# A change to a kernel

A Trainium2 kernel in raw Bass. Each change is traced through the code before it is run; then its result is given, and at the end why.

## The inputs

From the reference program:

~~~python
D_MODEL = 1024
BATCH = 1
SEQ = 1024
DEPTH = 1
N_MIXERS = 2
N_SB_LAYERS = (DEPTH + N_MIXERS - 1) // N_MIXERS
N_NSA_LAYERS = DEPTH // N_MIXERS
N_HEADS = 16
HEAD_DIM = 64
MIX_WIDTH = N_HEADS * HEAD_DIM
N_KV_HEADS = 4
GROUP = N_HEADS // N_KV_HEADS
SB_IN = 3 * MIX_WIDTH
NSA_IN = MIX_WIDTH + 6 * N_KV_HEADS * HEAD_DIM + 3 * N_HEADS
D_FF = ((8 * D_MODEL + 2) // 3 + 255) // 256 * 256
PLE_DIM = 256
Q_BLOCK = 128
REL_BUCKETS = 32
REL_MAX_DIST = 128
CMP_LEN = 32
CMP_STRIDE = 16
CMP_HIDDEN = 256
SEL_LEN = 64
SEL_TOPK = 16
WINDOW = 512
FORCED_SCORE = 100.0
EPS = 1e-6
_first_inputs = first_inputs
_narrow_inputs = first_inputs
EXPAND = 2
D_INNER = EXPAND * D_MODEL
D_CONV = D_INNER // 2
D_RET = D_INNER - D_CONV
RET_HEADS = 4
RET_QK_DIM = 256
RET_V_DIM = D_RET // RET_HEADS
CONV_WIDTH = 31
CHUNK = 128
ROPE_BASE = 10000.0
NORM_EPS = 1e-6
N_IN = 3 * D_CONV + 2 * RET_HEADS * RET_QK_DIM + 2 * D_RET
_first_inputs_2 = second_inputs
CHUNK_3 = 64
def setup_inputs(seed=0):
    out = dict(first_inputs(seed))
    for name, value in second_inputs(seed + 1).items():
        if name != "x":
            out[name + "_2"] = value
    for name, value in third_inputs(seed + 2).items():
        if name != "x":
            out[name + "_3"] = value
    return out
def setup_inputs(seed=0):
    import zlib
    import numpy as np
    out = dict(_drawn_inputs(seed))
    spreads = {}
    factors = {'conv_b_3': 2.71, 'ple_norm_w_3': 4.004}
    for name, (base, spread) in spreads.items():
        noise = np.random.default_rng([zlib.crc32(name.encode()), seed]).standard_normal(out[name].shape)
        drawn = base * np.exp(spread * noise) if base else spread * noise
        out[name] = __import__('jax').numpy.asarray(drawn.astype(out[name].dtype))
    for name, factor in factors.items():
        out[name] = (out[name] * factor).astype(out[name].dtype)
    return out
~~~

## The kernel

This version passes the check below. Parts that the changes do not touch are left out, as marked.

~~~python
from contextlib import ExitStack
import numpy as np
import concourse.bass as bass
from concourse import mybir
P = 128
D = 1024
KT = D // P
T = 1024
HALF = T // 2
F32 = mybir.dt.float32
F32R = mybir.dt.float32r
ACT = mybir.ActivationFunctionType
# ... lines 13 to 22 left out
CHUNKS = T // P
# ... lines 24 to 32 left out
SSD_HEADS, SSD_P, SSD_GROUPS, SSD_N = 16, 64, 4, 128
SSD_TAPS = 4
XBC_FIRST = 6
PHASES = [
# ... lines 37 to 42 left out
    ("ssd_out", 4, 2, 4), ("glu", 1, 16, 80),
# ... lines 44 to 132 left out
for _name in ("gate1", "s5_u", "xbc_first", "s5_z", "ssd_z", "xbc", "z_last", "ssd_out", "gate3"):
# ... lines 134 to 182 left out
class Count:
# ... lines 184 to 187 left out
    def value(self, more=0):
        return self.b + more if self.i is None else self.i * self.c + (self.b + more)
    def double(self, more=0):
        return 2 * self.b + more if self.i is None else self.i * (2 * self.c) + (2 * self.b + more)
    def half(self, more=0):
        if self.i is None:
# ... lines 194 to 200 left out
def build(nc, ins, out, last=None):
# ... lines 202 to 206 left out
    with ctx:
        sems = {}
        def S(name):
            if name not in sems:
                sems[name] = ctx.enter_context(nc.semaphore(name))
            return sems[name]
# ... lines 213 to 227 left out
        dt = sb("dt", [P, CHUNKS, SSD_HEADS])
        da = sb("da", [P, CHUNKS, SSD_HEADS])
        msum = sb("msum", [P, 2 * P])
        with ExitStack() as st:
            rv = sb("rv", [P, 6, CHUNKS], F32, st)
            gs = sb("gs", [P, 2, 2, KT], F32, st)
            gg = sb("gg", [P, KT], F32, st)
            vm = sb("vm", [P, CHUNKS], F32, st)
        dtmp = sb("dtmp", [P, CHUNKS, SSD_HEADS])
# ... lines 237 to 258 left out
        with ExitStack() as st:
# ... lines 260 to 262 left out
            vtok = sb("vtok", [P, 2, CHUNKS, 2 * P], F32, st)
# ... lines 264 to 295 left out
        with ExitStack() as st:
# ... lines 297 to 299 left out
            vt = sb("vt", [P, CHUNKS, 2 * P], F32, st)
# ... lines 301 to 310 left out
            cv = sb("cv", [P, KT, T], F32, st)
            yh = sb("yh", [P, 4, T], F32R, st)
            yl = sb("yl", [P, 4, T], F32R, st)
            yt = sb("yt", [P, 2, HALF], F32, st)
        with ExitStack() as st:
            spill = sb("spill", [P, 2, T], F32, st)
            xc = sb("xc", [P, 2, T + 16], F32, st)
            s5t = sb("s5t", [P, 2, 4, S5_TAU, S5_H], F32, st)
            pb = sb("pb", [P, 2, 4, S5_TAU, S5_H], F32, st)
            w1 = sb("w1", [P, 2, 2, 4, P], F32, st)
            dt_rows = w1[0:SSD_HEADS, 0, :, :, :].rearrange("p c q n -> p (c q n)")
            w3 = sb("w3", [P, 2, 8, S5_TAU, S5_H], F32, st)
            s5q = sb("s5q", [P, 2, S5_PAIRS, S5_RUN], F32, st)
            gm = sb("gm", [P, 8, S5_H], F32, st)
            b0 = sb("b0", [P, 2, 4, S5_H], F32, st)
            bm = sb("bm", [P, 2, 4, S5_H], F32, st)
            bc = sb("bc", [P, KT, 4, 4, S5_H], F32, st)
            u5 = sb("u5", [P, S5_GROUPS, S5_BLOCKS], F32, st)
            dec = sb("dec", [P, 3, CHUNKS, SSD_HEADS], F32, st)
        s5 = h[:, :, :].rearrange("p k t -> p (k t)").rearrange("p (c q b) -> p c q b", c=2, q=S5_PAIRS)
        with ExitStack() as st:
            f = sb("f", [P, 2, 16, P], F32, st)
            zf = sb("zf", [P, 2, KT, P], F32, st)
            xt = sb("xt", [P, D], F32, st)
            bt = sb("bt", [P, SSD_GROUPS * P], F32, st)
            xd = sb("xd", [P, D], F32, st)
            xe = sb("xe", [P, D], F32, st)
            csb = sb("csb", [P, SSD_HEADS, P], F32, st)
            lt = sb("lt", [P, SSD_HEADS, P], F32, st)
            z_tiles = [xd, xe]
            sm = sb("sm", [P, SSD_GROUPS, P], F32, st)
            state = sb("state", [P, D], F32, st)
            ys = sb("ys", [P, D], F32, st)
            dd = sb("dd", [P, KT, P], F32, st)
            gz = sb("gz", [P, D], F32, st)
            sq2 = sb("sq2", [P, D], F32, st)
        with ExitStack() as st:
            y5 = sb("y5", [P, 2, T], F32, st)
            yg = sb("yg", [P, 2, T], F32, st)
            y5h = sb("y5h", [P, KT, T], F32R, st)
            y5l = sb("y5l", [P, KT, T], F32R, st)
        with ExitStack() as st:
            z5 = sb("z5", [P, 2, T], F32, st)
            sig5 = sb("sig5", [P, 2, HALF], F32, st)
            vt5 = sb("vt5", [P, 2, HALF], F32, st)
        vh, vl = xh[:, 0:4, :], xl[:, 0:4, :]
        gate_spill = dram("gate_spill", [2, KT, P, T])
        conv_spill = dram("conv_spill", [KT, P, T])
        spills = dram("spills", [3 * KT + 16, P, T])
        y_spill = dram("y_spill", [D, S5_TAU, S5_BLOCKS])
        cs_rows = dram("cs_rows", [P, P])
        h_spill = dram("h_spill", [P, KT, T])
# ... lines 363 to 368 stand in the diff
            return Count(None, c, b) if isinstance(i, int) else Count(i, c, b)
        def turns(eng, n):
            yield 0
            with eng.Fori(1, n) as i:
                yield i
        STEPS = 8 * PAIRS
        def width(g):
            return (g % 8 + 1) * P
        def parts(g):
            return range(1 if width(g) <= HALF else 2)
        def part_width(g, c):
            return min(HALF, width(g) - c * HALF)
        def parts_before(g, c=0):
            return sum(2 * len(parts(s)) for s in range(g)) + 2 * c
        def xbc_unit(e):
            return units("xbc_first") + 2 * e if e < XBC_FIRST else units("xbc") + 2 * (e - XBC_FIRST)
        def xbc_panel(e):
            return panels("xbc_first") + e if e < XBC_FIRST else panels("xbc") + (e - XBC_FIRST)
        def turn_unit(name, kind, i):
            return units(name) + TURN_UNIT[kind, i]
        def ret_unit(kind, hd):
            return units("ret") + RET_UNIT[kind, hd]
        def ret_panel(kind, hd):
            return panels("ret") + RET_PANEL[kind, hd]
        def a_unit(key):
            return units("attn") + ATTN_UNIT[key]
        def a_panel(key):
            return panels("attn") + ATTN_PANEL[key[:2]]
        def evicted(eng, unit):
            eng.wait_ge(S(f"bank_free{unit.b % 2}"), unit.half(1))
        def produced(eng, unit):
            eng.wait_ge(S("unit_done"), unit.value(1))
        def all_evicted(eng, name):
            for b in range(2):
                eng.wait_ge(S(f"bank_free{b}"), (UNIT0[name] + TURNS[name] * UNITS[name]) // 2)
        @block.sync
        def _(sp):
            for s in range(2):
                sp.dma_start(raw[:, s].rearrange("p k n -> p (k n)"), wstream[s]).then_inc(S(f"panel_in{s}"), 16)
            def stream(first, last):
                with sp.Fori(first // 2, last // 2) as i:
                    for s in range(2):
                        sp.wait_ge(S("panel_split"), i * 4 + (2 * s - 2))
                        sp.dma_start(raw[:, s].rearrange("p k n -> p (k n)"), wstream[i * 2 + s]).then_inc(
                            S(f"panel_in{s}"), 16)
            def stream_one(q):
                sp.wait_ge(S("panel_split"), split_count(q - 2, 1))
                sp.dma_start(raw[:, q % 2].rearrange("p k n -> p (k n)"), wstream[q]).then_inc(
                    S(f"panel_in{q % 2}"), 16)
            def stream_around(first, last):
                for p in SPLIT_TOGETHER:
                    if p + 4 <= last:
# ... lines 421 to 428 left out
            else:
# ... lines 430 to 442 left out
                        sp.dma_start(u5[tau * S5_H:(tau + 1) * S5_H, :, :], u_channels[:, :, tau, :]
                                     ).then_inc(S("u5_in"), 16)
                    stream_one(q)
                q2 = PANEL0["ssd_out"] + 2
                stream(q1 + 6, q2)
                for c in range(CHUNKS):
                    if c:
                        sp.wait_ge(S("lt_spans"), 4 * c)
                    else:
                        sp.wait_ge(S("cs_stored"), 16)
                        sp.wait_ge(S("pc_ready"), KT)
                    sp.dma_start(csb[:, :, :].rearrange("p h t -> p (h t)"),
                                 cs_rows.rearrange("(c h) t -> c (h t)", c=CHUNKS)[c:c + 1].broadcast_to(
                                     [P, SSD_HEADS * P])).then_inc(S("csb_in"), 16)
                    for m in range(2 if c == 0 else 0):
                        sp.wait_ge(S(f"spilled{m}"), 16 * 19)
                    if c >= 2:
                        sp.wait_ge(S("gz_ready"), c - 1)
                    t = slice(c * P, (c + 1) * P)
                    sp.dma_start(f[:, c % 2], spills[3 * KT:3 * KT + 16, :, t].rearrange("k p t -> p k t")
                                 ).then_inc(S(f"f_in{c % 2}"), 16)
                    for m in range(2 if c == 0 else 0):
                        sp.wait_ge(S(f"spilled{m}"), 16 * 20)
                    sp.dma_start(zf[:, c % 2], spills[2 * KT:3 * KT, :, t].rearrange("k p t -> p k t")
                                 ).then_inc(S(f"z_in{c % 2}"), 16)
                    if c == 1:
                        sp.wait_ge(S("s5_added"), KT)
                        for tau in range(S5_TAU):
                            sp.dma_start(y_spill.rearrange("(g h) t b -> h g t b", h=S5_H)[:, D // S5_H - 8:, tau, :],
                                         u5[tau * S5_H:(tau + 1) * S5_H, D // S5_H - 8:, :]).then_inc(S("y_last"), 16)
                stream(q2, n_panels)
            sp.wait_ge(S("stored"), 128)
        @block.gpsimd
        def _(pool):
            nc.gpsimd.memset(eps[:, :], EPS).then_inc(S("eps"), 1)
            def split(panel, freed, back, gains=None, halves=range(2)):
                slot = panel.b % 2
                pool.wait_ge(S(f"panel_in{slot}"), panel.half(1) * 16)
                if gains is not None:
                    pool.wait_ge(S("setup"), 32)
                    nc.gpsimd.tensor_tensor(raw[:, slot], raw[:, slot],
                                            col(gains, 0, KT).unsqueeze(2).broadcast_to([P, KT, P]), ALU.mult
                                            ).then_inc(S("panel_weighed"), 1)
                if gains is not None:
                    pool.wait_ge(S("panel_weighed"), Count(panel.i, panel.c, panel.b - PANEL0["ssd_out"]).value(1))
                for part in halves:
                    k = slice(part * SLABS, (part + 1) * SLABS)
                    if freed is not None and part == 0:
                        pool.wait_ge(S("unit_half"), freed.value(-back))
                    if freed is not None and part == 1:
                        pool.wait_ge(S("unit_done"), freed.value())
                    nc.gpsimd.tensor_copy(wh[:, slot, k], raw[:, slot, k]).then_inc(S("panel_high"), 1)
# ... lines 495 to 500 stand in the diff
                    for m in range(PANELS[name]):
                        if PANEL0[name] + m in SPLIT_TOGETHER:
                            order[m:m + 2] = [(m, [0]), (m + 1, [0])]
                            order[m + 2:m + 2] = [(m, [1]), (m + 1, [1])]
                for m, halves in order:
# ... lines 506 to 511 stand in the diff
                return PANEL_UNITS[name][m]
            before = [(None, 0), (None, 0)]
            for name in run:
                n, dp = TURNS[name], PANELS[name]
                assert dp % 2 == 0 and PANEL0[name] % 2 == 0
                turn(name, None, before)
                if n > 1:
                    for i in range(1, n):
                        last = None if i == 1 else i - 1
                        turn(name, i, [(units(name, i) + (freed_after(name, last, dp - 2 + m) - UNITS[name]),
                                        PANEL_BACK[name][dp - 2 + m]) for m in range(2)])
                before = [(units(name) + ((n - 1) * UNITS[name] + PANEL_UNITS[name][dp - 2 + m]),
                           PANEL_BACK[name][dp - 2 + m]) for m in range(2)]
        @block.tensor
        def _(pe):
            def mm3(o, lh, ll, rh, rl, start, stop, signal_half=False, shared=False):
                mm = nc.tensor.matmul(o, lh, rh, start=start, stop=False, skip_group_check=shared)
                if signal_half:
                    mm.then_inc(S("unit_half"), 1)
                nc.tensor.matmul(o, lh, rl, start=False, stop=False, skip_group_check=shared)
                return nc.tensor.matmul(o, ll, rh, start=False, stop=stop, skip_group_check=shared)
            def v_unit(unit, panel, u):
                bank_free(unit)
                for half in range(2):
                    split_done(panel + 1, half)
                    for q in range(2):
                        t = slice((2 * u + q) * P, (2 * u + q + 1) * P)
                        for k in range(half * SLABS, (half + 1) * SLABS):
                            mm = mm3(banks[u % 2][:, q * 256:(q + 1) * 256], xh[:, k, t], xl[:, k, t],
                                     wh[:, :, k, :], wl[:, :, k, :], q == 0 and k == 0, k == KT - 1, shared=True)
                    mm.then_inc(S("unit_done" if half else "unit_half"), 1)
            def bank_free(unit):
                if unit.i is not None or unit.b >= 2:
                    pe.wait_ge(S(f"bank_free{unit.b % 2}"), unit.half())
            def split_done(panel, part):
                pe.wait_ge(S("panel_split"), split_count(panel.b, part) if panel.i is None else panel.double(part + 1))
            def tile(unit, slot, slabs, rhs, between=None, split=None, panel=None):
                for th in range(2):
                    if th and between is not None:
                        between()
                    bank_free(unit + th)
                    for n, (slab, (rh, rl)) in enumerate(zip(slabs, rhs)):
                        if panel is not None and th == 0 and slab % SLABS == 0:
                            split_done(panel, slab // SLABS)
                        if split is not None:
                            pe.wait_ge(S("norm_low"), SPLIT0[split] + th * KT + n + 1)
                        t = slice(th * HALF, (th + 1) * HALF)
                        mm = mm3(banks[th][:, :], wh[:, slot, slab, :], wl[:, slot, slab, :],
                                 rh[:, t], rl[:, t], n == 0, n == len(slabs) - 1)
                        if n == len(slabs) // 2 - 1:
                            mm.then_inc(S("unit_half"), 1)
                    mm.then_inc(S("unit_done"), 1)
# ... lines 564 to 652 left out
            def norm_sum(name, k):
# ... lines 654 to 668 left out
                for a, (x, weights, to) in enumerate(parts):
                    sums = banks[4][:, to].rearrange("p (n c) -> p n c", c=KT)
                    for c in range(CHUNKS):
# ... lines 672 to 675 left out
            def norm_spread(name, row, bank, sem):
                pe.wait_ge(S("norm_inv"), SECOND_NO[name] + 1)
                for c in range(CHUNKS):
                    mm = nc.tensor.matmul(banks[bank + c // 4][:, c % 4 * P:(c % 4 + 1) * P],
                                          rv[:, row, c:c + 1].broadcast_to([P, P]), M["ident"], start=True, stop=True)
# ... lines 681 to 686 left out
            def out_two(unit, panel, high, low, norm=None, second=None, sums_at=None):
                for n in range(KT):
                    if norm is not None and sums_at is None and n >= 3:
                        norm_sum(norm, n - 3)
                    if norm is not None and n == sums_at:
# ... lines 692 to 805 left out
            if "ffn_first" in run:
# ... lines 807 to 809 left out
                def hidden(unit, panel, split=None):
                    if split is not None:
                        first_pair(unit, panel, split)
                    for m in range(2 if split is not None else 0, 4):
# ... lines 814 to 961 left out
            def hidden_and_out(name, high, low, sem, norm, in_high=xh, in_low=xl, split=None):
                for kind, i in TURN_ORDER:
                    unit, panel = turn_unit(name, kind, i), panels(name) + TURN_PANEL[kind, i]
                    if kind == "in":
                        if split is not None and i == 0:
# ... lines 967 to 979 left out
            if "s5_u" in run:
# ... lines 981 to 1001 left out
                def dt_turn():
                    for th in range(2):
                        evicted(pe, units("dt") + th)
                    for c in range(CHUNKS):
                        mm = nc.tensor.transpose(banks[2][:, c * SSD_HEADS:(c + 1) * SSD_HEADS],
                                                 dt_rows[:, c * P:(c + 1) * P], M["ident"][0:SSD_HEADS, 0:SSD_HEADS])
                    mm.then_inc(S("dt_step"), 1)
                def dec_sum():
                    pe.wait_ge(S("da_ready"), 1)
                    for r, name in enumerate(("upto", "after", "ones")):
                        mm = nc.tensor.matmul(banks[3][:, r * P:(r + 1) * P], M[name],
                                              da[:, :, :].rearrange("p c h -> p (c h)"), start=True, stop=True)
                    mm.then_inc(S("dec_sum"), 1)
                def cs_turn():
                    pe.wait_ge(S("cs_kept"), 1)
                    nc.tensor.transpose(banks[2][:, 0:P], dtmp[:, :, :].rearrange("p c h -> p (c h)"), M["ident"]
                                        ).then_inc(S("dec_sum"), 1)
                def within_xbc(e):
                    n = S5_OUT_AFTER.get(e - 2)
                    if n is not None:
                        s5_outputs(n)
                    if e == DT_TURN:
                        dt_turn()
                    if e == DEC_SUM:
                        dec_sum()
                for e in range(XBC_FIRST, 16):
                    tile_x(xbc_unit(e), xbc_panel(e), between=lambda: within_xbc(e))
                for m in range(2):
                    def within_z():
                        if m == 0:
                            cs_turn()
                        s5_outputs(6 + m)
                    tile_x(units("z_last") + 2 * m, panels("z_last") + m, between=within_z)
            def ssd_turn_x(c):
                pe.wait_ge(S(f"f_in{c % 2}"), (c // 2 + 1) * 16)
                if c:
                    pe.wait_ge(S("xt_ready"), c)
                for q in range(8):
                    mm = nc.tensor.transpose(banks[q // 4][:, q % 4 * P:(q % 4 + 1) * P], f[:, c % 2, q, :], M["ident"])
                mm.then_inc(S("x_turned"), 1)
            def ssd_turn_b(c):
                if c:
                    pe.wait_ge(S("state_ready"), c + 1)
                for q in range(SSD_GROUPS):
                    mm = nc.tensor.transpose(banks[6][:, q * P:(q + 1) * P], f[:, c % 2, 8 + q, :], M["ident"])
                mm.then_inc(S("b_turned"), 1)
            def ssd_scores(c):
                for g in range(SSD_GROUPS):
                    mm = nc.tensor.matmul(banks[4][:, g * P:(g + 1) * P], f[:, c % 2, 8 + g, :], f[:, c % 2, 12 + g, :],
                                          start=True, stop=True)
                mm.then_inc(S("bc_done"), 1)
            def ssd_direct(c):
                if c:
                    pe.wait_ge(S("gz_ready"), c)
                else:
                    pe.wait_ge(S("dd_ready"), 1)
                for q in range(KT):
                    nc.tensor.matmul(banks[2 + q // 4][:, q % 4 * P:(q % 4 + 1) * P], f[:, c % 2, q, :], dd[:, q, :],
                                     start=q % 4 == 0, stop=False, skip_group_check=True)
            def ssd_intra(c):
                for hd in range(SSD_HEADS):
                    if hd % 4 == 0:
                        pe.wait_ge(S("w_masked"), 4 * c + hd // 4 + 1)
                    mm = nc.tensor.matmul(banks[2 + hd // 8][:, hd % 8 * SSD_P:(hd % 8 + 1) * SSD_P], lt[:, hd, :],
                                          xd[:, hd * SSD_P:(hd + 1) * SSD_P], start=False, stop=True,
                                          skip_group_check=True)
                mm.then_inc(S("intra_done"), 1)
            def ssd_inter(c):
                pe.wait_ge(S("state_ready"), c + 1)
                pe.wait_ge(S("sm_ready"), c + 1)
                for g in range(SSD_GROUPS):
                    mm = nc.tensor.matmul(banks[4 + g // 2][:, g % 2 * 256:(g % 2 + 1) * 256], f[:, c % 2, 12 + g, :],
                                          state[:, g * 256:(g + 1) * 256], start=True, stop=True)
                mm.then_inc(S("inter_done"), 1)
            def ssd_new(c):
                pe.wait_ge(S("xe_ready"), c + 1)
                pe.wait_ge(S("bt_ready"), c + 1)
                if c:
                    pe.wait_ge(S("gn_ready"), c)
                for g in range(SSD_GROUPS):
                    mm = nc.tensor.matmul(banks[6 + g // 2][:, g % 2 * 256:(g % 2 + 1) * 256],
                                          bt[:, g * P:(g + 1) * P], xe[:, g * 256:(g + 1) * 256],
                                          start=True, stop=True)
                mm.then_inc(S("new_done"), 1)
            def ssd_turn_y(c):
                pe.wait_ge(S("ys_ready"), c + 1)
                for q in range(8):
                    mm = nc.tensor.transpose(banks[2 + q // 4][:, q % 4 * P:(q % 4 + 1) * P],
                                             ys[:, q * P:(q + 1) * P], M["ident"])
                mm.then_inc(S("y_turned"), 1)
            def ssd_sums(c):
                pe.wait_ge(S("state_ready"), c + 2)
                pe.wait_ge(S("ssd_square"), c + 1)
                for m in range(2):
                    mm = nc.tensor.matmul(banks[7][:, :], M["ones"],
                                          sq2[:, :].rearrange("p (g m t) -> p g m t", g=SSD_GROUPS, m=2)[:, :, m, :],
                                          start=m == 0, stop=m == 1)
                mm.then_inc(S("ssd_sum"), 1)
            def ssd_out_half(m, th):
                bank_free(units("ssd_out") + pair_unit(m, th))
                t = slice(th * HALF, (th + 1) * HALF)
                for k in range(KT):
                    mm = mm3(banks[m][:, :], wh[:, m, k, :], wl[:, m, k, :], xh[:, k, t], xl[:, k, t], k == 0, k == KT - 1)
                    if k == SLABS - 1:
                        mm.then_inc(S("unit_half"), 1)
                mm.then_inc(S("unit_done"), 1)
            if "ssd_out" in run:
                all_evicted(pe, "z_last")
                pe.wait_ge(S("dec_ready"), 1)
                ssd_turn_x(0)
                pe.wait_ge(S("s5_added"), KT)
                ssd_scores(0)
                ssd_turn_b(0)
                ssd_direct(0)
                for c in range(CHUNKS):
# ... lines 1117 to 1121 left out
                    if c + 1 < CHUNKS:
                        ssd_turn_x(c + 1)
                    ssd_turn_y(c)
                    if c + 1 < CHUNKS:
# ... lines 1126 to 1128 left out
                split_done(panels("ssd_out") + 1, 1)
                pe.wait_ge(S("ssd_low"), CHUNKS // 2)
                ssd_out_half(0, 0)
                ssd_sums(CHUNKS - 1)
                ssd_out_half(1, 0)
                pe.wait_ge(S("ssd_low"), CHUNKS)
                for m in range(2):
                    ssd_out_half(m, 1)
                with pe.Fori(1, TURNS["ssd_out"]) as i:
                    for m in range(2):
                        tile_x(units("ssd_out", i) + 2 * m, panels("ssd_out", i) + m)
# ... lines 1140 to 1146 left out
        def _(act):
# ... lines 1148 to 1155 left out
            def norm_square(name, k, src=h, tile=None):
                tile = k if tile is None else tile
# ... lines 1158 to 1167 left out
            def norm_root(name):
# ... lines 1169 to 1179 left out
                A(rv[:, 0, :], banks[4][:, 0:CHUNKS], ACT.Sqrt, bias=eps[:, 0:1], scale=1.0 / D
# ... lines 1181 to 1391 left out
            def ret_v(hd, half, unit=None):
                for u in (2 * half, 2 * half + 1) if unit is None else (2 * half + unit,):
# ... lines 1394 to 1519 left out
            if "s5_u" in run:
# ... lines 1521 to 1640 left out
                A(dec[:, :, :, :].rearrange("p r c h -> p (r c h)"), banks[3][:, 0:3 * P], ACT.Exp
                  ).then_inc(S("dec_ready"), 1)
            def ssd_take_x(c):
                act.wait_ge(S("x_turned"), c + 1)
                if c:
                    act.wait_ge(S("xd_ready"), c)
                for q in range(2):
                    mm = A(xt[:, q * 512:(q + 1) * 512], banks[q][:, :], ACT.Copy)
                mm.then_inc(S("xt_ready"), 1)
            def ssd_exp(c):
                if c == 0:
                    act.wait_ge(S("y_stored"), (KT - 1) * S5_TAU * 16)
                else:
                    act.wait_ge(S("intra_done"), c)
# ... lines 1655 to 1663 left out
            def ssd_take_b(c):
                act.wait_ge(S("b_turned"), c + 1)
                if c:
                    act.wait_ge(S("new_done"), c)
# ... lines 1668 to 1683 left out
            if "ssd_out" in run:
# ... lines 1685 to 1689 left out
                for c in range(CHUNKS):
                    if c + 1 < CHUNKS:
# ... lines 1692 to 1697 left out
            if "glu" in run:
                act.wait_ge(S("ssd_low"), CHUNKS)
# ... lines 1700 to 1718 left out
                all_evicted(act, "ssd_out")
# ... lines 1720 to 1755 left out
        def _(dve):
# ... lines 1757 to 1779 left out
            def norm_inverse(name):
# ... lines 1781 to 1784 left out
                V.tensor_tensor(rv[:, 2, :], rv[:, 2, :], banks[4][:, KT:KT + CHUNKS], ALU.mult
# ... lines 1786 to 1832 left out
            def add_tiles(unit, gates=None, half_way=None, norm=None, then=None):
                for n in range(KT):
                    if n == KT // 2 and half_way is not None:
                        half_way()
                    for th in range(2):
                        t = slice(th * HALF, (th + 1) * HALF)
                        produced(dve, unit + (2 * n + th))
                        if gates is None:
# ... lines 1841 to 1845 left out
                    if norm is not None and n:
                        norm_add(norm, n - 1)
                    if then is not None:
# ... lines 1849 to 1953 left out
            if "ffn_first" in run:
# ... lines 1955 to 1961 left out
                def hidden(unit, gh_before, parity, first=False):
                    for m in range(2):
                        paired = first and m == 0
                        for th in range(2):
                            if paired and th == 0:
                                continue
                            if m or unit.i is not None:
# ... lines 1969 to 2120 left out
            def shift_values(hd, u):
                v, mean = vt[:, 2 * u:2 * u + 2, :], vm[:, 2 * u:2 * u + 2]
                dve.wait_ge(S("v_centered"), 8 * hd + 2 * u + 1)
                V.scalar_tensor_tensor(v, mean.unsqueeze(2).broadcast_to([P, 2, RET_DIM]), -1.0 / RET_DIM, v, ALU.mult,
# ... lines 2125 to 2246 left out
            if "s5_u" in run:
# ... lines 2248 to 2255 left out
                def powers(n, first):
                    r = []
                    for c in range(2):
                        q = s5p[:, c, first:first + S5_TAU, 4 * n:4 * n + 4]
                        q = q if first else q[:, ::-1]
                        r.append(q.rearrange("p a q -> p q a").unsqueeze(3).broadcast_to([P, 4, S5_TAU, S5_H]))
                    return r
                def over_tau(t):
                    return [x.unsqueeze(2).broadcast_to([P, 4, S5_TAU, S5_H]) for x in t]
                def s5_kernel(n):
                    if n:
                        dve.wait_ge(S("gm_done"), n)
                    q = [s5c[:, c, 4 * n:4 * n + 4].unsqueeze(2).broadcast_to([P, 4, S5_H]) for c in range(2)]
# ... lines 2269 to 2307 left out
                def within_run(j):
                    shape = [P, 2, S5_PAIRS, S5_RUNS]
                    a = [powers_a[:, c, :, 0:1].unsqueeze(1).broadcast_to(shape) for c in range(2)]
                    advance(runs[:, :, :, :, j], runs[:, :, :, :, j - 1], a, shape)
                def next_run(g):
                    shape = [P, 2, S5_PAIRS, S5_RUN]
                    a = [powers_a[:, c].unsqueeze(1).broadcast_to(shape) for c in range(2)]
                    advance(runs[:, :, :, g, :], runs[:, :, :, g - 1, S5_RUN - 1:S5_RUN].broadcast_to(shape), a, shape,
# ... lines 2316 to 2318 left out
                while m < S5_RUN:
                    last_ = [s5q[:, c, :, m - 1:m].broadcast_to([P, S5_PAIRS, m]) for c in range(2)]
                    tmp = [t[:, 0:S5_PAIRS * m].rearrange("p (q j) -> p q j", j=m) for t in flat5]
                    complex_product(link, [s5q[:, c, :, m:2 * m] for c in range(2)],
                                    [s5q[:, c, :, 0:m] for c in range(2)], last_, tmp)
                    m *= 2
                dve.wait_ge(S("bc_in"), 16)
                s5_kernel(0)
                def xbc_taps(e):
                    m = e % 2
                    dve.wait_ge(S("x_first"), e + 1)
                    for k in range(1, SSD_TAPS):
                        w = col("conv_w_3", e * SSD_TAPS + k)
                        o, a_in = spill[:, m, :], xc[:, m, k:k + T]
                        if k > 1:
                            dve.wait_ge(S("x_step"), 2 * e + k - 1)
                        V.scalar_tensor_tensor(o, a_in, w, o, ALU.mult, ALU.add).then_inc(
                            S("x_step" if k < SSD_TAPS - 1 else "xo_ready"), 1)
                def step_widths():
                    dve.wait_ge(S("dt_step"), 6)
                    V.scalar_tensor_tensor(dt[:, :, :], dt[:, :, :], 0.0, dtmp[:, :, :], ALU.max, ALU.add
                                           ).then_inc(S("dt_step"), 1)
                    dve.wait_ge(S("dt_step"), 7)
                    V.scalar_tensor_tensor(da[:, :, :], dt[:, :, :], -1.0,
                                           expA[:, :].unsqueeze(1).broadcast_to([P, CHUNKS, SSD_HEADS]), ALU.mult,
                                           ALU.mult).then_inc(S("da_ready"), 1)
                dve.wait_ge(S("zeroed"), 3)
                for e in range(XBC_FIRST):
                    xbc_taps(e)
                for n in range(KT):
                    if n + 1 < KT:
                        s5_kernel(n + 1)
                    if n:
                        s5_local(n - 1)
                s5_local(KT - 1)
                s5_product(0)
                dve.wait_ge(S("s5_stored"), KT)
                link(V.tensor_copy(powers_a, s5q[:, :, :, :]))
                for j in range(1, S5_RUN):
                    within_run(j)
                for g in range(1, 4):
                    next_run(g)
                for e in range(XBC_FIRST, 16):
                    xbc_taps(e)
                    if e < XBC_FIRST + 2:
                        for g in range(2):
                            next_run(4 + 2 * (e - XBC_FIRST) + g)
                    if e in S5_ADD_AFTER:
                        s5_add(S5_ADD_AFTER[e])
                    if S5_OUT_AFTER.get(e):
                        s5_product(S5_OUT_AFTER[e])
                    if e == DT_TURN:
                        dve.wait_ge(S("dt_step"), 1)
                        V.tensor_tensor(dt[:, :, :], banks[2][:, 0:P].rearrange("p (c h) -> p c h", h=SSD_HEADS),
                                        col("dt_bias_3", 0, 16).unsqueeze(1).broadcast_to([P, CHUNKS, SSD_HEADS]), ALU.add
                                        ).then_inc(S("dt_step"), 1)
# ... lines 2375 to 2403 stand in the diff
                                M["upto"].unsqueeze(1).broadcast_to([P, SSD_GROUPS, P]), ALU.mult
                                ).then_inc(S("sm_ready"), 1)
            def ssd_weights(c):
                dve.wait_ge(S("sm_ready"), c + 1)
                for g in range(SSD_GROUPS):
                    dve.wait_ge(S("lt_ready"), 4 * c + g + 1)
                    l4 = lt[:, 4 * g:4 * g + 4, :]
                    V.tensor_tensor(l4, l4, sm[:, g, :].unsqueeze(1).broadcast_to([P, 4, P]), ALU.mult
                                    ).then_inc(S("w_masked"), 1)
            def ssd_output(c):
                dve.wait_ge(S("inter_done"), c + 1)
                if c:
                    dve.wait_ge(S("y_turned"), c)
                for q in range(2):
                    mm = V.tensor_tensor(heads(ys, q), banks[4 + q][:, :].rearrange("p (h d) -> p h d", d=SSD_P),
                                         per_head(dec[:, 0, c, :], q), ALU.mult)
                link(mm)
                dve.wait_ge(S("intra_done"), c + 1)
                for q in range(2):
                    y = ys[:, q * 512:(q + 1) * 512]
                    mm = V.tensor_tensor(y, y, banks[2 + q][:, :], ALU.add)
                mm.then_inc(S("ys_ready"), 1)
            def ssd_state(c):
                for q in range(2):
                    mm = V.tensor_tensor(heads(state, q), heads(state, q), per_head(dec[:, 2, c, :], q), ALU.mult)
                link(mm)
                dve.wait_ge(S("new_done"), c + 1)
                for q in range(2):
                    y = state[:, q * 512:(q + 1) * 512]
                    mm = V.tensor_tensor(y, y, banks[6 + q][:, :], ALU.add)
                mm.then_inc(S("state_ready"), 1)
            gz8 = gz[:, :].rearrange("p (k t) -> p k t", t=P)
            gz4 = gz[:, :].rearrange("p (g m t) -> p g m t", g=SSD_GROUPS, t=P)
            def ssd_gate(c):
                dve.wait_ge(S("y_turned"), c + 1)
                dve.wait_ge(S(f"z_in{c % 2}"), (c // 2 + 1) * 16)
                if c:
                    dve.wait_ge(S("ssd_low"), c)
                for q in range(2):
                    mm = V.tensor_tensor(gz[:, q * 512:(q + 1) * 512], zf[:, c % 2, 4 * q:4 * q + 4, :].rearrange(
                        "p k t -> p (k t)"), banks[2 + q][:, :], ALU.mult)
                mm.then_inc(S("gz_ready"), 1)
            def ssd_scale(c):
                dve.wait_ge(S("rs_ready"), c + 1)
                V.tensor_tensor(gz4, gz4, banks[7][:, :].rearrange("p (g t) -> p g t", t=P).unsqueeze(2).broadcast_to(
                    [P, SSD_GROUPS, 2, P]), ALU.mult).then_inc(S("gn_ready"), 1)
            def ssd_low(c):
                t = slice(c * P, (c + 1) * P)
# ... lines 2452 to 2459 stand in the diff
                V.tensor_tensor(dd[:, :, :], M["ident"].unsqueeze(1).broadcast_to([P, KT, P]),
                                col("ssd_D_3", 0, KT).unsqueeze(2).broadcast_to([P, KT, P]), ALU.mult
                                ).then_inc(S("dd_ready"), 1)
                dve.wait_ge(S("state_ready"), 1)
                ssd_weights(0)
                for c in range(CHUNKS):
                    ssd_output(c)
# ... lines 2467 to 2479 stand in the diff
                dve.wait_ge(S("h_moved"), 32)
                for k in range(KT):
                    for u in (2 * k, 2 * k + 1):
                        m, th = pair_tile(u, k < 2)
                        t = slice(th * HALF, (th + 1) * HALF)
                        produced(dve, units("ssd_out") + u)
                        TT(h[:, m, t], banks[u % 2][:, :], h[:, m, t], ALU.add).then_inc(S(f"bank_free{u % 2}"), 1)
                    dve.wait_ge(S("yg_high"), k + 1)
                    TT(y5l[:, k, :], yg[:, k % 2, :], y5h[:, k, :].bitcast(F32), ALU.subtract
                       ).then_inc(S("yg_low"), 1)
                def glu_low(i, m):
                    for th in range(2):
                        t, y = slice(th * HALF, (th + 1) * HALF), 2 * (i % 2) + m
                        dve.wait_ge(S("vh_ready"), 4 * i + 2 * m + th + 1)
                        TT(vl[:, y, t], vt5[:, th, :], vh[:, y, t].bitcast(F32), ALU.subtract
                           ).then_inc(S("vl_ready"), 1)
                for kind, i in TURN_ORDER:
                    unit = turn_unit("glu", kind, i)
                    if kind == "out":
                        add_tiles(unit, half_way=(lambda: side_low(2)) if i == 3 else None,
                                  norm="ple3" if i == 3 else None,
                                  then=lambda n: glu_low(i + 1, 1) if n == 0 and i < 3 else None)
                        continue
                    dve.wait_ge(S("z5_in"), 16 * (i + 1))
                    for m in range(2):
                        for th in range(2):
                            e, t = 4 * i + 2 * m + th, slice(th * HALF, (th + 1) * HALF)
                            v = vt5[:, th, :]
                            if e >= 2:
                                dve.wait_ge(S("vl_ready"), e - 1)
                            link(TT(v, y5h[:, 2 * i + m, t].bitcast(F32), y5l[:, 2 * i + m, t].bitcast(F32), ALU.add))
                            evicted(dve, unit + (2 * m + th))
                            link(TT(v, v, sig5[:, th, :], ALU.mult))
                            TT(v, v, z5[:, m, t], ALU.mult).then_inc(S("v_ready"), 1)
                        if m == 0 or i == 0:
                            glu_low(i, m)
                norm_split("ple3", gain("ple_norm_w_3"))
            if "gate3" in run:
                gate_add("gate3", 1, "last_final")
                dve.wait_ge(S("norm_spread"), 2 * INV0["last_final"] + 2)
                for k in range(KT):
                    for th in range(2):
                        t = slice(th * HALF, (th + 1) * HALF)
                        V.scalar_tensor_tensor(h[:, k, t], h[:, k, t], col("final_norm_w_3", k), banks[2 + th][:, :],
                                               ALU.mult, ALU.mult).then_inc(S("h_final"), 1)
def lay_out(a):
    def tiles(w):
        k, n = w.shape
        return w.reshape(k // P, P, n // P, P).transpose(2, 1, 0, 3)
    def slabs(w):
        k, n = w.shape
        return w.reshape(k // P, P, n // P, P).transpose(0, 2, 1, 3)
# ... lines 2532 to 2585 left out
    for name, (c, n) in COLS.items():
# ... lines 2587 to 2592 left out
        elif name == "ssd_D_3":
            cols[:, c:c + n] = np.repeat(w.reshape(-1), SSD_P).reshape(n, P).T
        elif name in ("dt_bias_3", "A_log_3"):
            cols[:, c:c + n] = np.broadcast_to(w.reshape(1, n), (P, n))
# ... lines 2597 to 2608 left out
    dt = np.broadcast_to(a["s5_log_dt_3"][0][:, None], (S5_GROUPS, S5_N))
# ... lines 2610 to 2641 left out
~~~

## The check

Each version is built for the chip and then run in the instruction-level simulator with its race detector on. The run must end, and the outputs must be finite and agree with the reference within bounds. A version can fail by a data race, a semaphore race, a deadlock, NaN or inf, wrong values, a read of memory that it has not written, or a refusal by the build. The simulator fills memory that was never written with NaN and refuses most reads of bytes that still belong to an earlier tile.

## Change 1, to the kernel above

~~~diff
--- before.py
+++ after.py
@@ -363,6 +363,10 @@
         wstream = ins["wstream"]
         block = ctx.enter_context(nc.Block())
         cs_turned = msum[:, 0:P]
+        def heads(t, q):
+            return t[:, q * 512:(q + 1) * 512].rearrange("p (h d) -> p h d", d=SSD_P)
+        def per_head(t, q):
+            return t[:, 8 * q:8 * q + 8].unsqueeze(2).broadcast_to([P, 8, SSD_P])
         def settled(eng):
             eng.wait_ge(S("setup"), 32)
         def at(i, c, b):
@@ -495,6 +499,25 @@
                     pool.wait_ge(S("panel_high"), split_count(panel.b, part) if panel.i is None else panel.double(part + 1))
                     nc.gpsimd.tensor_tensor(wl[:, slot, k], raw[:, slot, k], wh[:, slot, k].bitcast(F32),
                                             ALU.subtract).then_inc(S("panel_split"), 1)
+            def ssd_weigh_x(c):
+                pool.wait_ge(S("xt_ready"), c + 1)
+                if c:
+                    pool.wait_ge(S("intra_done"), c)
+                else:
+                    pool.wait_ge(S("spilled0"), 16 * 20)
+                for q in range(2):
+                    mm = nc.gpsimd.tensor_tensor(heads(xd, q), heads(xt, q), per_head(dt[:, c, :], q), ALU.mult)
+                mm.then_inc(S("xd_ready"), 1)
+            def ssd_decay_x(c):
+                pool.wait_ge(S("xd_ready"), c + 1)
+                pool.wait_ge(S("dec_ready"), 1)
+                if c:
+                    pool.wait_ge(S("new_done"), c)
+                else:
+                    pool.wait_ge(S("spilled1"), 16 * 20)
+                for q in range(2):
+                    mm = nc.gpsimd.tensor_tensor(heads(xe, q), heads(xd, q), per_head(dec[:, 1, c, :], q), ALU.mult)
+                mm.then_inc(S("xe_ready"), 1)
             def turn(name, i, before):
                 order = [(m, range(2)) for m in range(PANELS[name])]
                 if i is None:
@@ -506,6 +529,10 @@
                     freed, back = before[m] if m < 2 else (units(name, i) + freed_after(name, i, m - 2),
                                                            PANEL_BACK[name][m - 2])
                     split(panels(name, i) + m, freed, back, "ssd_norm_w_3" if name == "ssd_out" else None, halves)
+                if name == "ssd_out" and i is None:
+                    for c in range(CHUNKS):
+                        ssd_weigh_x(c)
+                        ssd_decay_x(c)
             def freed_after(name, i, m):
                 if i is None and m < 2 and name in ("ffn_first", "conv", "pw", "s5_u", "ssd_out"):
                     return FIRST_FREED[m]
@@ -2375,29 +2402,6 @@
                     if e == DT_DECAY:
                         step_widths()
                 s5_add(7)
-            def heads(t, q):
-                return t[:, q * 512:(q + 1) * 512].rearrange("p (h d) -> p h d", d=SSD_P)
-            def per_head(t, q):
-                return t[:, 8 * q:8 * q + 8].unsqueeze(2).broadcast_to([P, 8, SSD_P])
-            def ssd_weigh_x(c):
-                dve.wait_ge(S("xt_ready"), c + 1)
-                if c:
-                    dve.wait_ge(S("intra_done"), c)
-                else:
-                    dve.wait_ge(S("spilled0"), 16 * 20)
-                for q in range(2):
-                    mm = V.tensor_tensor(heads(xd, q), heads(xt, q), per_head(dt[:, c, :], q), ALU.mult)
-                mm.then_inc(S("xd_ready"), 1)
-            def ssd_decay_x(c):
-                dve.wait_ge(S("xd_ready"), c + 1)
-                dve.wait_ge(S("dec_ready"), 1)
-                if c:
-                    dve.wait_ge(S("new_done"), c)
-                else:
-                    dve.wait_ge(S("spilled1"), 16 * 20)
-                for q in range(2):
-                    mm = V.tensor_tensor(heads(xe, q), heads(xd, q), per_head(dec[:, 1, c, :], q), ALU.mult)
-                mm.then_inc(S("xe_ready"), 1)
             def ssd_mask(c):
                 dve.wait_ge(S("bc_done"), c + 1)
                 V.tensor_tensor(sm[:, :, :], banks[4][:, :].rearrange("p (g t) -> p g t", t=P),
@@ -2452,8 +2456,6 @@
                 dve.wait_ge(S("ssd_high"), c + 1)
                 V.tensor_tensor(xl[:, :, t], gz8, xh[:, :, t].bitcast(F32), ALU.subtract).then_inc(S("ssd_low"), 1)
             if "ssd_out" in run:
-                ssd_weigh_x(0)
-                ssd_decay_x(0)
                 ssd_mask(0)
                 dve.wait_ge(S("y_stored"), (KT - 1) * S5_TAU * 16)
                 V.memset(state[:, :], 0.0).then_inc(S("state_ready"), 1)
@@ -2467,13 +2469,10 @@
                     ssd_state(c)
                     if c:
                         ssd_low(c - 1)
-                    if c + 1 < CHUNKS:
-                        ssd_weigh_x(c + 1)
                     ssd_gate(c)
                     if c + 1 < CHUNKS:
                         ssd_mask(c + 1)
                         ssd_weights(c + 1)
-                        ssd_decay_x(c + 1)
                     ssd_scale(c)
                 ssd_low(CHUNKS - 1)
             if "glu" in run:
~~~

### Trace

1. Hunks in order.
 - `heads` and `per_head` move out to the enclosing scope; only views, no memory.
 - The gpsimd block gains `ssd_weigh_x` (reads xt, dt; writes xd; waits xt_ready, intra_done or spilled0; raises xd_ready) and `ssd_decay_x` (reads xd, dec; writes xe; waits xd_ready, dec_ready, new_done or spilled1; raises xe_ready).
 - `turn` runs both for the 8 chunks after the splits of `ssd_out` with `i is None`.
 - The vector definitions and their calls for chunk 0, `ssd_weigh_x(c + 1)` and `ssd_decay_x(c + 1)` go away, with their waits.

2. Legality. xd, xt, xe, dt and dec all come from `sb(...)`, so Pool reads no PSUM. Each half is [128, 8, 64] by [128, 8, 1 broadcast]; 8 x 64 = 512 columns, and q = 0, 1 covers 1024. The passing Pool code already multiplies by an `unsqueeze(2).broadcast_to` operand. `heads` remains visible to `ssd_output` and `ssd_state` through the enclosing scope. Legal, and there is no new allocation.

3. Is dt finished before Pool reads it at c = 0? The vector engine writes it in `step_widths`, then waits `dt_step` 7 and raises `da_ready`. PE `dec_sum` waits `da_ready`; the scalar engine raises `dec_ready` on the Exp of bank 3. PE waits `dec_ready` before `ssd_turn_x(0)`, which raises x_turned; `ssd_take_x(0)` then raises xt_ready to 1, on which Pool waits. dt is ordered, and dec by Pool's own `dec_ready` wait.

4. Pool's own dependence. `ssd_decay_x(c)` reads what `ssd_weigh_x(c)` wrote and waits `xd_ready >= c + 1`: 1, 4 and 8 at c = 0, 3 and 7. The Trainium skill (GPSIMD Engine Reference) says consecutive Pool instructions do not synchronise the cores, and prescribes such a completion wait where one reads partitions that a different core wrote in the one before. Each core also works on its own 16 partitions in order, so the q = 1 increment covers q = 0. Both halves are covered.

5. Overwrites. xt: `ssd_take_x(c)` waits `xd_ready >= c`, the previous weighing. xd against the matmuls: `ssd_weigh_x(c)` waits `intra_done >= c`, so c = 1 waits for intra 0 and c = 7 for intra 6. xd against Pool's own previous decay: `ssd_weigh_x(c)` also waits `xt_ready >= c + 1`, raised after PE's `ssd_turn_x(c)`, which follows `ssd_new(c - 1)` and its `xe_ready >= c` wait. xe: `ssd_decay_x(c)` waits `new_done >= c`. For chunk 0, spilled0 and spilled1 at 320 cover the z-tile use of xd and xe. These close.

6. Could Pool's new place in its stream deadlock? `q2 = PANEL0["ssd_out"] + 2`, and `stream(q1 + 6, q2)` brings both first panels before the chunk loop, so the splits ahead of weighing need no chunk work from sync. At c = 0 Pool needs xt_ready 1 and dec_ready 1. At c = 1 it needs xt_ready 2, intra_done 1, new_done 1; x-turning of chunk 1 follows PE's work for chunk 0, and xd_ready 1 and xe_ready 1 are already posted. At c = 7 it needs counts 8, 7 and 7. Later panel splits wait on units of `ssd_out`, which PE starts after the chunks. No cycle appears in the printed waits.

7. Which waits left the vector queue? xt_ready, intra_done, new_done, dec_ready and spilled0/1. `ssd_output(c)` reads dec after `inter_done`, and PE passed `dec_ready` earlier. It waits intra_done itself, and `ssd_state` waits new_done itself. `ssd_mask(0)` waits `bc_done`, issued after PE's dec_ready wait. `state` is cleared after `y_stored`. The vector side keeps what it needs for its own printed reads.

8. Who tells PE that xd is ready? `ssd_intra` reads `xd[:, hd * SSD_P:(hd + 1) * SSD_P]` for 16 heads. Its only wait is
 `pe.wait_ge(S("w_masked"), 4 * c + hd // 4 + 1)`.
 That is 1..4 at c = 0, 13..16 at c = 3, 29..32 at c = 7. `w_masked` is raised by the vector engine in `ssd_weights`, on lt. Formerly `ssd_weigh_x(0)` preceded `ssd_weights(0)` on that queue, and `ssd_weigh_x(c + 1)` preceded `ssd_weights(c + 1)`; w_masked therefore carried xd by vector order. Now xd comes from Pool and that link is gone.

9. Does w_masked still carry xd indirectly? It needs `sm_ready >= c + 1`, from `ssd_mask` on bc_done, from `ssd_scores`; that matmul reads f only. It needs lt_ready from the scalar engine; the printed start of `ssd_exp(c)` waits y_stored at c = 0 and `intra_done >= c` later, meaning the preceding chunk. `ssd_take_x(c)` waits `xd_ready >= c`, also the preceding chunk, not c + 1. `ssd_direct(0)` needs dd_ready, and later ones gz_ready of the chunk before. None reaches `xd_ready >= c + 1`. Lines 1655 to 1663 of `ssd_exp` are left out; nothing printed links them to xd.

10. Could another PE wait stand earlier? `ssd_new(c)` waits `xe_ready >= c + 1`, and xe follows xd on Pool. If it were issued before `ssd_intra(c)`, xd would be ordered. The five lines holding these calls, 1117 to 1121, are left out. `ssd_inter`, printed, waits only state_ready and sm_ready. `ssd_sums(c - 1)` waits state_ready and ssd_square, neither of which carries the new xd. The order of intra and new is thus not shown. The vector consumer does use intra first: `ssd_output(c)` waits intra_done, and `ssd_state(c)` afterwards waits new_done. That makes the intra-first order likelier without proving it.

11. What would intra-first give at c = 0? Pool may still be multiplying into xd when w_masked reaches 1 to 4, and PE reads xd with no ordering. At c = 1, Pool starts weighing after intra_done 1 and xt_ready 2, while the vector engine independently raises w_masked 5 to 8. The same gap returns at every chunk. A detector of unordered accesses reports it even when the timing happens to deliver good values.

12. Does the end of the phase lose an order too? `ssd_low` 8 follows `ssd_scale(7)`, after `ssd_state(7)` waited new_done 8, which required xe_ready 8. Pool's last xd and xe work is therefore complete before the glu phase's `ssd_low` wait. Closed.

13. Weighing. Dtypes, overwrites and queue progress hold. The weak access is PE's read of xd in `ssd_intra`: its w_masked wait stood for xd only because the same vector queue wrote xd first. Unless the omitted loop places `ssd_new` ahead of it, Pool's write and PE's read are unordered from chunk 0. The forecast is a data race on xd, with the omitted call order as the remaining uncertainty.

Verdict before the run: it fails with a data race (chance of passing: 22 in 100).

### Result

The version failed with a data race.

~~~text
RaceCondition: Single-core race (core 0)
READ(xd) without proper synchronization with prior op WRITE(xd) which is Pool instruction #937, but this READ is only synchronized with Pool instructions through #926.
Prior Instruction I-2369 :  PL TensorTensor wait:S[spilled0]>=320 out=[dt.float32@xd_set:[[1024, 128], [1, 512]]] in=[dt.float32@xt_set:[[1024, 128], [1, 512]], dt.float32@dt_set:[[128, 128], [1, 8], [0, 64]]] op=AluOpType.mult 
Current Instruction I-15543 :  PE Matmult wait:S[w_masked]>=1 out=[dt.float32@bank2_set:[[512, 128], [1, 64]]] in=[dt.float32@xd_set:[[1024, 128], [1, 64]], dt.float32@lt_set:[[2048, 128], [1, 128]]] start_tensor_calc=False stop_tensor_calc=True tile_size=(128, 128) tile_position=(0, 0) 
~~~

## Trying a fix

Steps 8 to 11 found it: PE matmul I-15543 reads `xd` behind `w_masked` >= 1 only, while Pool #937 (I-2369, `spilled0` >= 320) writes it and PE is synchronized only through Pool #926. `ssd_intra(c)` must itself wait for `xd_ready` c + 1.

~~~diff
--- before.py
+++ after.py
@@ -1087,4 +1087,5 @@
                                      start=q % 4 == 0, stop=False, skip_group_check=True)
             def ssd_intra(c):
+                pe.wait_ge(S("xd_ready"), c + 1)
                 for hd in range(SSD_HEADS):
                     if hd % 4 == 0:
~~~

`xd_ready` rises once per chunk, on the second half, so c + 1 covers both Pool writes. Pool reaches it from `xt_ready` c + 1 and `intra_done` c, both of earlier PE work, so no cycle forms. All increments come from Pool in order. `xe` already has its wait in `ssd_new`. The remaining risk is another order the vector queue once carried, such as one in the left-out scalar lines; that looks small. Chance of passing: 87 in 100.

The patched version passed the check.

The run confirms that one wait closes the reported race and that no second fault shows in the simulator; the patched version was not run on a chip. The patch cures the fault and keeps both multiplies on Pool. Heads 0 to 7 read only the first half of `xd`, but wait for the second-half multiply too. The forecast's `intra_done` c applies from chunk 1 on; at chunk 0 Pool waits for `spilled0`. The scalar engine raises `xt_ready`, after PE's `x_turned`. The forecast that no cycle forms also rests on the order of PE's calls in the chunk loop, of which lines 1117 to 1121 and 1126 to 1128 are left out; the run that passed shows that no deadlock arises.

## Why change 1 failed

The deciding rule comes from the Trainium skill's architecture page: engines run in parallel and only semaphores order them. Before the change, the vector queue ran `ssd_weigh_x(0)` before `ssd_weights(0)`, and `ssd_weigh_x(c + 1)` before `ssd_weights(c + 1)`, so the signal of the second covered the first. A chip could therefore read a stale or half-written `xd` (not run).

The trace in hindsight. The forecast was right. Step 8 decided it, and step 9 closed the printed detours.

Step 7's list of waits that left the vector queue is short by one: the removed `ssd_decay_x` also held `dve.wait_ge(S("xd_ready"), c + 1)`. The vector engine no longer reads `xd`, so its own printed reads lose nothing by it.

Step 6 says that the x-turning of chunk 1 follows PE's work for chunk 0. In the printed loop `ssd_turn_x(c + 1)` stands before `ssd_turn_y(c)`, so it follows only part of that work; this adds no cycle.

Step 10 rested on left-out lines for the order of `ssd_new` and `ssd_intra`, and called intra-first likelier. The message settles that doubt for chunk 0: no wait that covers the write to `xd`, such as `xe_ready`, had come before. Step 9 also left part of `ssd_exp` unseen; the same message shows no link through it. The failing run stopped before the later chunks of step 11; the patched version ran them with the added wait.

To carry over. When a producer moves from one engine's queue to another, list every reader of its output and find the semaphore each waits on; a wait on a later instruction of the old queue no longer covers the moved write, unless another wait orders that instruction after it.
